# A change to a kernel

A Trainium2 kernel in raw Bass. Each change is traced through the code before it is run; then its result is given, and at the end why.

## The inputs

From the reference program:

~~~python
D_MODEL = 1024
BATCH = 1
SEQ = 256
DEPTH = 1
D_MIX = D_MODEL
D_MLSTM = D_MIX // 2
D_DIFF = D_MIX - D_MLSTM
ML_HEADS = 4
ML_HD = D_MLSTM // ML_HEADS
CONV_W = 4
CHUNK = 128
DA_HEADS = 4
DA_VD = D_DIFF // DA_HEADS
DA_QD = DA_VD // 2
Q_BLOCK = 128
REL_BUCKETS = 32
REL_MAX_DIST = 128
N_GROUPS = 4
EXP_PER_GROUP = 8
N_EXPERTS = N_GROUPS * EXP_PER_GROUP
TOP_K_FINE = 2
D_FF_EXP = 512
EPS = 1e-6
SUBLN_EPS = 1e-5
IN_COLS = 3 * D_MLSTM + 3 * D_DIFF
DEPTH_2 = 2
PLE_DIM = 256
D_FF = 2816
ROPE_THETA = 10000.0
RET_THETA = 10000.0
N_NORMS = 7
A_HEADS = 4
A_DK = 128
A_DV = 128
A_CHUNK = 64
B_Q_HEADS = 8
B_KV_HEADS = 2
B_HEAD_DIM = 64
B_WINDOW = 128
B_BLOCK = 128
C_HEADS = 4
C_DK = 256
C_DV = 512
C_CHUNK = 128
N_EVEN = (DEPTH_2 + 1) // 2
N_ODD = DEPTH_2 // 2
A_KW = A_HEADS * A_DK
A_VW = A_HEADS * A_DV
B_QW = B_Q_HEADS * B_HEAD_DIM
B_KW = B_KV_HEADS * B_HEAD_DIM
EVEN_IN = 2 * A_KW + 2 * A_VW + B_QW + 2 * B_KW
EVEN_OUT = A_VW + B_QW
C_KW = C_HEADS * C_DK
def setup_inputs(seed=0):
    out = dict(first_inputs(seed))
    for name, value in second_inputs(seed + 1).items():
        if name != "x":
            out[name + "_2"] = value
    return out
def setup_inputs(seed=0):
    import zlib
    import numpy as np
    out = dict(_drawn_inputs(seed))
    spreads = {}
    factors = {'b_rg': 3.401,
     'b_re': 3.521,
     'hgrn_lb_2': 6.872,
     'conv_b': 5.058,
     'm_norm_g': 3.312,
     'm_skip': 12.664,
     'da_norm_g': 2.976,
     'norm2_g': 2.815}
    for name, (base, spread) in spreads.items():
        noise = np.random.default_rng([zlib.crc32(name.encode()), seed]).standard_normal(out[name].shape)
        drawn = base * np.exp(spread * noise) if base else spread * noise
        out[name] = __import__('jax').numpy.asarray(drawn.astype(out[name].dtype))
    for name, factor in factors.items():
        out[name] = (out[name] * factor).astype(out[name].dtype)
    return out
~~~

## The kernel

This version passes the check below. Parts that the changes do not touch are left out, as marked.

~~~python
from contextlib import ExitStack
import numpy as np
import concourse.bass as bass
from concourse import mybir
ALU = mybir.AluOpType
ACT = mybir.ActivationFunctionType
F32 = mybir.dt.float32
F32R = mybir.dt.float32r
I32 = mybir.dt.int32
AX = mybir.AxisListType.X
P = 128
T = 256
NT = T // P
D = 1024
KC = D // P
# ... lines 16 to 25 left out
EPS = 1e-6
# ... lines 27 to 78 left out
ALWAYS, FIRST, SECOND = _tables()
DECAYS = _decays()
ALWAYS_NAMES = ("ident", "mask3", "before", "slot", "tie")
def two_block_kernel(nc, a, out):
    x_in = a["x"].rearrange("b (t p) d -> p (b t) d", p=P)
# ... lines 84 to 86 left out
    with ctx:
        def sb(name, shape, dt=F32):
            return ctx.enter_context(nc.sbuf_tensor(name, shape, dt))
        signals = {}
        def sig(name):
            if name not in signals:
                signals[name] = ctx.enter_context(nc.semaphore(name))
            return signals[name]
# ... lines 95 to 103 left out
        scr = sb("scr", [P, 2048])
        cA = sb("cA", [P, ALWAYS.shape[1]])
        cB = sb("cB", [P, SECOND.shape[1]])
        gb = sb("gb", [P, D])
        vrow = gb[:, 0:256]
        vcol = sb("vcol", [P, 256])
        sm = sb("sm", [P, 176])
        nrounds_i = sb("nrounds_i", [1, 8], I32)
        acc = ctx.enter_context(nc.psum_tensor("acc", [P, 4, 512], F32))
        pw = ctx.enter_context(nc.psum_tensor("pw", [P, 4, 512], F32))
# ... lines 114 to 118 left out
        ident = cst("ident")
# ... lines 120 to 154 left out
        zr = ctx.enter_context(nc.sbuf_tensor("zr", [P, P], F32R))
# ... lines 156 to 172 left out
        junk1 = arena[:, 8192:10240].rearrange("p (t d) -> p t d", t=NT)
# ... lines 174 to 201 left out
            def more(self, name, n=1):
                self.seen[name] = self.seen.get(name, 0) + n
                self.eng.wait_ge(sig(name), self.seen[name])
# ... lines 205 to 207 left out
        def _(sp):
            w = Waits(sp)
            def load(ep, u, src, it=0, shape="p k n -> p (k n)"):
                sp.wait_ge(sig(f"{ep}_used"), it * RING + (u + 1))
                if not isinstance(it, int):
                    sp.wait_ge(sig("x_loaded"), 16)
                slot = u % RING
                k = src.shape[1]
# ... lines 216 to 225 stand in the diff
            def expert_unit(n, x):
                j = n % 6
                if j < 4:
                    wt = (a["w_eg"], a["w_eu"])[j % 2]
                    k0 = 4 * (j // 2)
                    src = wt[0, bass.ds(x, 1)].rearrange("o (p k) n -> p (o k) n", k=KC)[:, k0:k0 + 4, :]
                else:
                    src = a["w_ed"][0, bass.ds(x, 1)].rearrange("o (p k) n -> p (o k) n", k=4)[:, 2 * (j - 4):2 * (j - 4) + 2, :]
                dst = mring[:, M_SLOT[n], :].rearrange("p (k n) -> p k n", k=src.shape[1])
                sp.dma_start(dst, src).then_inc(sig(f"m_landed{n}"), 16)
            last_on = {(NA - 1 - d) % RING: NA - 1 - d for d in range(RING)}
            for n in range(PU):
                sp.wait_ge(sig("a_used"), RING + last_on[M_SLOT[n] % RING] + 1)
                expert_unit(n, n // 6)
            with sp.Fori(0, PAIRS - 1) as q:
                for n in range(PU):
                    sp.wait_ge(sig("m_used"), q * PU + (n + 1))
                    sp.wait_ge(sig("x_loaded"), 16)
                    expert_unit(n, q * 2 + (2 + n // 6))
            sp.wait_ge(sig("rounds_ready"), 1)
            nr = sp.value_load(nrounds_i[0:1, 0:1], min_val=0, max_val=ROUNDS - 1)
            with sp.If(nr > 0):
                with sp.Fori(0, nr) as r:
                    with sp.Fori(0, PAIRS) as q:
                        for n in range(PU):
                            sp.wait_ge(sig("m_used"), r * (PAIRS * PU) + q * PU + ((PAIRS - 1) * PU + n + 1))
                            sp.wait_ge(sig("x_loaded"), 16)
# ... lines 253 to 256 left out
            for u in range(2):
                sp.wait_ge(sig("m_used"), nr * (PAIRS * PU) + ((PAIRS - 1) * PU + M_SLOT.index(u) + 1))
                sp.wait_ge(sig("x_loaded"), 16)
                sp.dma_start(raw[:, u, :].rearrange("p (k n) -> p k n", k=KC), cols_unit(w1, u * FF)).then_inc(sig(f"b_landed{u}"), 16)
# ... lines 261 to 288 left out
            sp.wait_ge(sig("out_ready"), 1)
            sp.dma_start(out_v, x[:, :, :]).then_inc(sig("out_stored"), 16)
            sp.wait_ge(sig("out_stored"), 16)
        @block.gpsimd
        def _(pool):
            w = Waits(pool)
            def small(dst, src, name):
                pool.dma_start(dst, src, allow_slow_non_contiguous=True).then_inc(sig(name), 16)
            def gain(vec, offset):
                small(gb[:, :], bass.AP(vec.tensor, offset, [[0, P], [1, D]]), "gain_loaded")
# ... lines 299 to 307 stand in the diff
            small(vrow[V_SK:V_SK + 4, 128:256], a["m_skip"].rearrange("l (c p) -> (l c) p", p=P), "rows")
            small(vrow[V_DA:V_DA + 1, 128:256], a["da_norm_g"], "rows")
# ... lines 310 to 315 stand in the diff
            small(gbias[0:NH, :], bass.AP(a["b_mgate"].tensor, 0, [[1, NH], [NH, 2]]), "mweights")
            small(lamq[0:64, :], bass.AP(a["lambda_qk"].tensor, 0, [[1, 64], [64, 4]]), "mweights")
            pool.memset(relb[32:33, :], NEG).then_inc(sig("relb_neg"), 1)
            small(relb[0:32, :], a["rel_bias"], "relb")
            w.more("bias_rows")
            pool.dma_start(scratch_dram, brow[0:NH, :].unsqueeze(1).broadcast_to([NH, P, 384])).then_inc(sig("bias_stored"), 16)
            pool.wait_ge(sig("bias_stored"), 16)
            small(btile, bass.AP(scratch_dram.tensor, P - 1, [[384 - 1, P], [P * 384, NH], [1, T]]), "btile")
            w.more("btile_used")
            gain(a["norm2_g"], 0)
            small(wr[:, :, 0:4], a["w_rg"][0].rearrange("(p c) g -> p c g", c=KC), "router")
            small(wr[:, :, 4:36], a["w_re"][0].rearrange("(p c) g j -> p c (g j)", c=KC), "router")
            small(br[:, 0:4], bass.AP(a["b_rg"].tensor, 0, [[0, P], [1, 4]]), "router")
            small(br[:, 4:36], bass.AP(a["b_re"].tensor, 0, [[0, P], [1, 32]]), "router")
# ... lines 330 to 372 left out
        def _(pe):
            w = Waits(pe)
            def mm(out, lhs, rhs, start=True, stop=True):
                return pe.matmul(out, lhs, rhs, start=start, stop=stop, skip_group_check=True)
# ... lines 377 to 402 left out
            def rows(ep, u, chunk, start, stop, it=0, per=0, final=False):
# ... lines 404 to 415 left out
            def turn_tokens(src, name, xn_signals):
                if xn_signals:
                    w.more(name, xn_signals)
                for c in range(KC):
                    for t in range(NT):
                        last = pe.transpose(pw[:, c // 2, (c % 2) * T + t * P:(c % 2) * T + (t + 1) * P],
                                            src(t, c), ident)
                    if c % 2:
# ... lines 424 to 442 stand in the diff
            w.more("lam_prod")
            mm(acc[:, 1, 16:18], cst("mask3")[0:64, P:2 * P], sm[0:64, 88:90]).then_inc(sig("psum_for_act"), 1)
            for u in range(4, 7):
                project(u)
# ... lines 447 to 453 left out
            for u in range(7, 10):
                project(u)
# ... lines 456 to 466 left out
            last.then_inc(sig("psum_for_act"), 1)
# ... lines 468 to 531 left out
            rows("a", 15, 6, False, True)
            pe.wait_ge(sig("a_used"), NA + RING)
            turn_tokens(lambda t, c: h2[:, t, c, :], "h2_ready", 2)
            w.more("h2T", 4)
            w.more("router", 64)
            for t in range(NT):
                for c in range(KC):
                    last = mm(acc[:, 0, t * 36:(t + 1) * 36], h2T[:, c, t * P:(t + 1) * P], wr[:, c, :], c == 0, c == KC - 1)
            last.then_inc(sig("psum_for_dve"), 1)
            w.more("masks")
            ones = cst("mask3")[:, P:2 * P]
            mm(acc[:, 1, 0:32], cst("before"), masks[:, 0, :])
            mm(acc[:, 1, 32:64], cst("before"), masks[:, 1, :], True, False)
# ... lines 545 to 552 stand in the diff
                        last = mm(pw[:, 2 + half, k * P:(k + 1) * P], h2[:, t, 4 * half + k, :],
                                  sel[:, t, :, :].rearrange("p e s -> p (e s)"), t == 0, t == 1)
                last.then_inc(sig(("gathered_low", "gathered")[half]), 1)
            def gate_up(e, i):
                for k in range(KC):
# ... lines 558 to 562 left out
                    for gu_ in range(2):
                        wt = mring[:, M_SLOT[n + gu_], (k % 4) * 512:(k % 4 + 1) * 512]
                        last = mm(pw[CAP * gu_:CAP * (gu_ + 1), 0, :], xk, wt, k == 0, k == KC - 1)
# ... lines 566 to 571 left out
            def down(e, i):
                for j in range(2):
                    n = 6 * e + 4 + j
                    pe.wait_ge(sig(f"m_landed{n}"), i * 16 + 16)
                    for cc in range(2):
                        c = 2 * j + cc
                        for half in range(2):
                            wt = mring[:, M_SLOT[n], cc * D + half * 512:cc * D + (half + 1) * 512]
                            last = mm(pw[CAP * half:CAP * (half + 1), 1, :], hid[:, c, :], wt, c == 0, c == 3)
                    last.then_inc(sig("m_used"), 1)
            def scatter(e):
                for t in range(NT):
                    for half in range(2):
# ... lines 585 to 591 stand in the diff
            zero(acc[:, 0, :])
            zero(acc[:, 1, :])
            pe.wait_ge(sig("sel_ready"), 1)
            gather(0)
# ... lines 596 to 629 left out
            pe.sem_inc(sig("b_used"), RING)
# ... lines 631 to 633 left out
            def turn_normed(idle=19):
                keep_clock(idle)
                for t in range(NT):
                    w.more("diag_ready")
                    for c in range(KC):
                        last = mm(pw[:, c // 2, (c % 2) * T + t * P:(c % 2) * T + (t + 1) * P],
                                  x[:, t, c * P:(c + 1) * P], diag[:, t, :])
                        if t == NT - 1 and c % 2:
                            last.then_inc(sig("turned"), 1)
# ... lines 643 to 658 left out
            def ple(l):
# ... lines 660 to 664 left out
                last.then_inc(sig("psum_for_act"), 1)
# ... lines 666 to 818 left out
        def num_copy(w, act, h):
            w.more("heads_ready")
            src = pw[:, 2 + h % 2, 0:258].rearrange("p (t d) -> p t d", t=NT)
            act.activation(sm[:, 32:40].rearrange("p (t h) -> p t h", t=NT)[:, :, h:h + 1], src[:, :, P:P + 1],
                           ACT.Copy).then_inc(sig("den_copied"), 1)
            act.wait_ge(sig("den_copied"), h + 1)
            act.activation(ob[:, :, h, :], src[:, :, 0:P], ACT.Copy).then_inc(sig("heads_copied"), 1)
        @block.scalar
        def _(act):
            w = Waits(act)
            def split(ep, u, it=0, per=0):
                act.wait_ge(sig(f"{ep}_landed{u % RING}"), 16 * ((per // RING) * it + (u // RING + 1)))
                act.activation(wh[:, u % RING, :], raw[:, u % RING, :], ACT.Copy).then_inc(sig(f"{ep}_hi"), 1)
            def used(ep, u, it=0, per=0):
                act.wait_ge(sig(f"{ep}_used"), per * it + (u + 1 + RING))
            def rms(scale=1.0, bias=0.0, src=None, n=2):
                w.more("meansq_ready")
                act.activation(sm[:, 12:12 + n], sm[:, 10:10 + n] if src is None else src, ACT.Sqrt,
                               scale=scale, bias=bias).then_inc(sig("rms_ready"), 1)
            def norm_in(col):
                rms()
                w.more("rstd_ready")
                act.activation(scr[:, D:2 * D], x[:, 1, :], ACT.Copy, scale=sm[:, 15:16]).then_inc(sig("xn_ready"), 1)
                highs(col, KC)
            def highs(col, n, chunk=0):
                for c in range(n):
                    if c % 2 == 0:
                        w.more("turned")
                    src = pw[:, c // 2, (c % 2) * T:(c % 2 + 1) * T]
                    act.activation(ah[:, chunk + c, :], src, ACT.Copy, scale=1.0 if col is None else col(c)).then_inc(sig("high"), 1)
            def silu_table():
# ... lines 850 to 860 stand in the diff
                used("a", u)
                src = pw[:, u % 4, :]
                if u in (4, 5):
                    act.activation(pF[:, u * 512:(u + 1) * 512], src, ACT.Sigmoid).then_inc(sig("proj_evac"), 1)
                elif u < 10:
                    act.activation(pF[:, u * 512:(u + 1) * 512], src, ACT.Copy).then_inc(sig("proj_evac"), 1)
                else:
# ... lines 868 to 876 stand in the diff
                    w.more("dve_result")
                    act.activation(cact, cact, ACT.Silu).then_inc(sig("cact"), 1)
                if u == 9:
                    w.more("qk_psum")
                    act.activation(qm.rearrange("p (b n) -> p b n", b=2), acc[:, 0:2, :], ACT.Copy).then_inc(sig("qm"), 1)
            w.more("dve_result")
            act.activation(scr[0:NH, 1024:1280], scr[0:NH, 1280:1536], ACT.Exp, scale=-1.0).then_inc(sig("gate_exp"), 1)
            w.more("gate_exp")
            act.activation(scr[0:NH, 1280:1536], scr[0:NH, 1024:1280], ACT.Ln, bias=1.0).then_inc(sig("act_result"), 1)
            w.more("psum_for_act")
            act.activation(vt1[:, :, :, 0:P], acc[:, 2:4, :].rearrange("p t (h d) -> p t h d", h=NH), ACT.Copy).then_inc(sig("vt1"), 1)
# ... lines 888 to 894 left out
            for h in range(NH):
                w.more("exponents_ready")
                e = scr[:, 768 + 384 * (h % 2):768 + 384 * (h % 2 + 1)]
                act.activation(e, e, ACT.Exp, scale=-1.0).then_inc(sig("exponentials"), 1)
# ... lines 899 to 902 left out
            act.activation(sm[:, 72:80], sm[:, 64:72], ACT.Sqrt).then_inc(sig("act_result"), 1)
            for h in range(NH):
                w.more("head_gated")
                act.activation(ah[:, h, :], arena[:, F_C + h * T:F_C + (h + 1) * T], ACT.Copy).then_inc(sig("high"), 1)
            def diff_copies(h):
                w.more("weights_turned_psum")
                act.activation(dmixT, acc[:, 2, 0:384], ACT.Copy).then_inc(sig("weights_turned"), 1)
                w.more("heads_ready")
                act.activation(ob2[:, :, h, :], acc[:, 3, (h % 2) * T:(h % 2 + 1) * T].rearrange("p (t d) -> p t d", t=NT),
                               ACT.Copy).then_inc(sig("heads_copied"), 1)
            for h in range(NH):
                w.more("exponents_ready", 2)
                for c in range(2):
                    k = 96 + 4 * (h % 2) + c
                    lo = dlog[h % 2]
                    act.activation(lo[:, c, 0:P], lo[:, c, 0:P], ACT.Exp, bias=sm[:, k:k + 1],
                                   accum_out=sm[:, k + 8:k + 9]).then_inc(sig("exponentials"), 1)
                    act.activation(lo[:, c, P:P + T], lo[:, c, P:P + T], ACT.Exp, bias=sm[:, k + 2:k + 3],
                                   accum_out=sm[:, k + 10:k + 11]).then_inc(sig("exponentials"), 1)
# ... lines 922 to 925 left out
            act.activation(sm[:, 72:80], sm[:, 64:72], ACT.Sqrt).then_inc(sig("act_result"), 1)
            w.more("heads_turned", 2)
            w.more("lam")
            for h in range(NH):
                act.activation(ah[:, 4 + h, :], pw[:, h // 2, (h % 2) * T:(h % 2 + 1) * T], ACT.Copy,
                               scale=sm[:, 93:94]).then_inc(sig("high"), 1)
            split("a", 15)
            sqrt_table()
            for t in range(NT):
                w.more("x_new")
                act.activation(junk1[:, t, :], x[:, t, :], ACT.Square, accum_out=sm[:, 10 + t:11 + t]).then_inc(sig("act_step"), 1)
            w.more("act_step", 2)
            act.activation(sm[:, 12:14], sm[:, 10:12], ACT.Sqrt, scale=1.0 / D, bias=sm[:, 168:169]).then_inc(sig("rms_ready"), 1)
            for b in range(4):
                w.more("turned")
                act.activation(h2T[:, 2 * b:2 * b + 2, :], pw[:, b, :].rearrange("p (c t) -> p c t", c=2), ACT.Copy).then_inc(sig("h2T"), 1)
# ... lines 942 to 947 left out
            act.activation(xg_low, pw[:, 2, :], ACT.Copy).then_inc(sig("xg_ready"), 1)
# ... lines 949 to 952 left out
            with act.Fori(0, nr * PAIRS + PAIRS) as i:
                for e in range(2):
                    act.wait_ge(sig("m_used"), i * PU + (6 * e + 4))
                    act.activation(gu, pw[:, 0, :], ACT.Copy).then_inc(sig("gu_ready"), 1)
# ... lines 957 to 959 left out
                act.activation(xg_low, pw[:, 2, :], ACT.Copy).then_inc(sig("xg_ready"), 1)
# ... lines 961 to 967 left out
            def norm_in(col):
                sqrt_table()
                for t in range(NT):
                    w.more("x_new")
                    act.activation(junk[:, t, :], x[:, t, :], ACT.Square, accum_out=sm[:, 10 + t:11 + t]).then_inc(sig("act_step"), 1)
                    w.more("act_step")
                    act.activation(sm[:, 12 + t:13 + t], sm[:, 10 + t:11 + t], ACT.Sqrt, scale=1.0 / D,
                                   bias=eps_col(1.0)).then_inc(sig("rms_ready"), 1)
# ... lines 976 to 997 left out
            def residual_rms(u, factor):
                sqrt_table()
                for t in range(NT):
# ... lines 1001 to 1012 left out
                    act.activation(sm[:, 12 + t:13 + t], sm[:, 10 + t:11 + t], ACT.Sqrt, scale=factor / D,
                                   bias=eps_col(factor)).then_inc(sig("rms_ready"), 1)
# ... lines 1015 to 1018 left out
            def trig(l):
                w.more("dve_result")
                _, _, cos, sin = rope[l]
# ... lines 1022 to 1037 left out
            def even():
# ... lines 1039 to 1076 left out
                for h in range(8):
                    k = 96 + 8 * (h % 2)
                    w.more("exponents_ready")
                    for t, (c0, n) in enumerate(((0, P), (P, T))):
                        e = swl[h % 2][:, c0:c0 + n]
                        act.activation(e, e, ACT.Exp, bias=sm[:, k + t:k + t + 1], accum_out=sm[:, k + 2 + t:k + 3 + t]).then_inc(sig("exponentials"), 1)
                    act.activation(sm[:, k + 4:k + 6], sm[:, k:k + 2], ACT.Exp, bias=sinks[:, h:h + 1]).then_inc(sig("exponentials"), 1)
                    if h >= 1:
                        w.more("weights_turned_psum")
                        act.activation(swt[(h - 1) % 2], acc[:, (h - 1) % 2, 0:384], ACT.Copy).then_inc(sig("weights_turned"), 1)
                w.more("weights_turned_psum")
                act.activation(swt[1], acc[:, 1, 0:384], ACT.Copy).then_inc(sig("weights_turned"), 1)
                w.more("sw_out", 2)
                for b in range(2):
                    act.activation(ah[:, 4 + 2 * b:6 + 2 * b, :].rearrange("p c t -> p (c t)"), pw[:, 2 + b, :], ACT.Copy).then_inc(sig("high"), 1)
                for h in range(NH):
                    w.more("heads_ready")
                    act.activation(oh[:, :, h, :], pw[:, 2 + h % 2, 0:T].rearrange("p (t d) -> p t d", t=NT), ACT.Copy).then_inc(sig("heads_copied"), 1)
                w.more("dve_result")
                act.activation(sm[:, 72:80], sm[:, 64:72], ACT.Sqrt).then_inc(sig("act_result"), 1)
                for h in range(NH):
                    w.more("head_gated")
                    act.activation(ah[:, h, :], ga[:, h * T:(h + 1) * T], ACT.Copy).then_inc(sig("high"), 1)
                ahead(UB[(0, "ffn2")], 2)
                residual_rms(UB[(0, "mix_out")] + 3, 1.0)
            def odd():
# ... lines 1103 to 1122 left out
                for h in range(NH):
                    w.more("heads_ready")
                    for t in range(NT):
                        g = t * 4 + h
                        act.activation(oo[:, g, :], pw[:, 2 + t, :], ACT.Copy).then_inc(sig("ro_saved"), 1)
                        act.activation(scr[:, 1536:2048], pw[:, 2 + t, :], ACT.Square, accum_out=sm[:, 136 + g:137 + g]).then_inc(sig("ro_copied"), 1)
                        w.more("ro_copied")
                    act.activation(sm[:, 144 + h:152:4], sm[:, 136 + h:144:4], ACT.Sqrt, scale=1.0 / 512,
                                   bias=eps_col(1.0)).then_inc(sig("act_result"), 1)
                for b in range(8):
                    w.more("ry", 2)
                    act.activation(ah[:, 2 * b:2 * b + 2, :].rearrange("p c t -> p (c t)"), go[:, b * 512:(b + 1) * 512], ACT.Copy).then_inc(sig("out_high"), 1)
# ... lines 1135 to 1144 left out
        def _(dve):
            w = Waits(dve)
            def then(ins, name="dve_step", n=1):
                ins.then_inc(sig(name), 1)
                w.more(name, n)
            def split(ep, u, it=0, per=0):
                dve.wait_ge(sig(f"{ep}_hi"), per * it + (u + 1))
                dve.tensor_tensor(wl[:, u % RING, :], raw[:, u % RING, :], wh[:, u % RING, :].bitcast(F32),
                                  ALU.subtract).then_inc(sig(f"{ep}_lo"), 1)
            def mean_square(eps=EPS):
                for t in range(NT):
                    dve.tensor_tensor_reduce(scr[:, t * D:(t + 1) * D], x[:, t, :], x[:, t, :], 1.0 / D, eps,
                                             ALU.mult, ALU.add, sm[:, 10 + t:11 + t]).then_inc(sig("dve_step"), 1)
                w.more("dve_step", 2)
                dve.sem_inc(sig("meansq_ready"), 1)
            def norm_in(col):
                mean_square()
                w.more("rms_ready")
                then(dve.reciprocal(sm[:, 14:16], sm[:, 12:14]))
                dve.sem_inc(sig("rstd_ready"), 1)
                dve.tensor_scalar(scr[:, 0:D], x[:, 0, :], sm[:, 14:15], None, ALU.mult).then_inc(sig("xn_ready"), 1)
                w.passed("xn_ready", 2)
                lows(col, KC)
            def lows(col, n, chunk=0):
                for c in range(n):
                    if c % 2 == 0:
                        w.more("high", 2)
                    src = pw[:, c // 2, (c % 2) * T:(c % 2 + 1) * T]
                    hi = rd[:, chunk + c, :]
                    if col is None:
                        ins = dve.tensor_tensor(al[:, chunk + c, :], src, hi, ALU.subtract)
# ... lines 1176 to 1191 stand in the diff
                w.more("psum_for_dve")
# ... lines 1193 to 1198 stand in the diff
                        tap = small_col(V_CW + (3 - s) * 4 + c)
                        if s == 0:
                            ins = dve.tensor_scalar(dst, src, tap, small_col(V_CB + c), ALU.mult, ALU.add)
                        else:
                            ins = dve.scalar_tensor_tensor(dst[:, s:T], src[:, 0:T - s], tap, dst[:, s:T], ALU.mult, ALU.add)
                        ins.then_inc(sig("dve_step"), 1)
                    w.more("dve_step", 4)
                dve.sem_inc(sig("dve_result"), 1)
            def lam():
                w.more("act_result")
                then(dve.tensor_tensor(sm[:, 92:93], sm[:, 90:91], sm[:, 91:92], ALU.subtract))
                then(dve.tensor_scalar(sm[:, 92:93], sm[:, 92:93], LAM0, None, ALU.add))
                then(dve.tensor_scalar(sm[:, 93:94], small_col(V_DA), 1.0 - LAM0, None, ALU.mult))
                dve.sem_inc(sig("lam"), 1)
            def gate_rows():
# ... lines 1214 to 1217 left out
                then(dve.tensor_scalar(f, acc[0:NH, 0, T:2 * T], gbias[0:NH, 1:2], None, ALU.add), n=2)
                then(dve.tensor_scalar(g_abs, f, -1.0, None, ALU.mult))
                dve.tensor_tensor(g_abs, f, g_abs, ALU.max).then_inc(sig("dve_result"), 1)
                dve.tensor_scalar(g_i, acc[0:NH, 0, 0:T], gbias[0:NH, 0:1], None, ALU.add).then_inc(sig("dve_step"), 1)
# ... lines 1222 to 1224 left out
                fsum = scr[0:NH, 1024:1280]
                then(dve.tensor_tensor_scan(fsum, ones_row, f, 0.0, ALU.mult, ALU.add))
                then(dve.tensor_tensor(a_row, g_i, fsum, ALU.subtract))
                then(dve.tensor_tensor_scan(mx_row, ones_row, a_row, 0.0, ALU.mult, ALU.max))
                then(dve.tensor_tensor(nm_row, fsum, mx_row, ALU.add))
# ... lines 1230 to 1236 stand in the diff
                if u == 5:
                    bias_rows()
                    convolution()
                if u == 8:
# ... lines 1241 to 1252 left out
            def exponents(h):
# ... lines 1254 to 1257 left out
                dve.sem_inc(sig("exponents_ready"), 1)
                return e
            exponents(0)
            for h in range(NH):
# ... lines 1262 to 1271 left out
                dve.sem_inc(sig("weights_ready"), 1)
                dve.sem_inc(sig("pairs_used"), 1)
# ... lines 1274 to 1293 left out
            def head_rstd(src, eps):
# ... lines 1295 to 1297 left out
                dve.tensor_scalar(sm[:, 64:72], sm[:, 64:72], 1.0 / P, eps, ALU.mult, ALU.add).then_inc(sig("dve_result"), 1)
# ... lines 1299 to 1312 left out
            def diff_soft(h):
# ... lines 1314 to 1317 left out
                for t, (c0, n) in enumerate(((0, P), (P, T))):
                    bias = btile[:, h, T - n:T].unsqueeze(1).broadcast_to([P, 2, n])
                    dve.scalar_tensor_tensor(lo[:, :, c0:c0 + n], b[:, :, c0:c0 + n], 64 ** -0.5, bias, ALU.mult, ALU.add).then_inc(sig("dve_step"), 1)
                w.more("dve_step", 2)
                dve.sem_inc(sig("pairs_used"), 1)
# ... lines 1323 to 1326 left out
            for h in range(NH):
# ... lines 1328 to 1343 left out
                dve.sem_inc(sig("weights_ready"), 1)
            dve.sem_inc(sig("btile_used"), 1)
# ... lines 1346 to 1350 left out
            w.more("heads_turned")
            for h in range(NH):
                if h % 2 == 0:
                    w.more("high", 2)
# ... lines 1355 to 1361 stand in the diff
            w.more("dve_step", 3)
            dve.wait_ge(sig("a_used"), NA + RING)
            for t in range(NT):
                xt = x[:, t, :].rearrange("p (b n) -> p b n", b=2)
                dve.tensor_tensor(xt, xt, acc[:, 2 * t:2 * t + 2, :], ALU.add).then_inc(sig("x_new"), 1)
            w.more("x_new", 2)
            w.more("rms_ready")
            then(dve.reciprocal(sm[:, 14:16], sm[:, 12:14]))
            w.more("gain_loaded", 16)
            for t in range(NT):
                dve.scalar_tensor_tensor(h2[:, t, :, :].rearrange("p k f -> p f k"), x[:, t, :].rearrange("p (f k) -> p f k", k=KC), sm[:, 14 + t:15 + t],
                                         gb[:, :].rearrange("p (f k) -> p f k", k=KC), ALU.mult, ALU.mult).then_inc(sig("h2_ready"), 1)
            w.more("h2_ready", 2)
            dve.sem_inc(sig("gain_free"), 1)
# ... lines 1376 to 1380 left out
            for t in range(NT):
                dve.tensor_tensor(lr[:, t, :], acc[:, 0, t * 36:(t + 1) * 36], br, ALU.add).then_inc(sig("dve_step"), 1)
# ... lines 1383 to 1398 left out
            dve.sem_inc(sig("dve_result"), 1)
            prod = rt[:, 96:160]
            for t in range(NT):
                dve.tensor_tensor(prod[:, t * 32:(t + 1) * 32].rearrange("p (g j) -> p g j", g=4), le[:, t, :].rearrange("p (g j) -> p g j", g=4),
                                  ghot[:, t, :].unsqueeze(2).broadcast_to([P, 4, 8]), ALU.mult).then_inc(sig("dve_step"), 1)
# ... lines 1404 to 1412 left out
            dve.sem_inc(sig("dve_result"), 1)
# ... lines 1414 to 1425 left out
            for t in range(NT):
                g4 = ghot[:, t, :].unsqueeze(2).broadcast_to([P, 4, 8])
                for val, dst in ((both, masks), (hot1, gate_all)):
                    dve.tensor_tensor(dst[:, t, 0:32].rearrange("p (g j) -> p g j", g=4), g4,
                                      val[:, t, :].unsqueeze(1).broadcast_to([P, 4, 8]), ALU.mult).then_inc(sig("dve_step"), 1)
            w.more("dve_step", 4)
            dve.sem_inc(sig("masks"), 1)
            w.more("psum_for_dve")
            for t in range(NT):
                dve.scalar_tensor_tensor(pos_all[:, t, 0:32], masks[:, t, :], -BIG, acc[:, 1, t * 32:(t + 1) * 32], ALU.mult, ALU.add).then_inc(sig("dve_step"), 1)
            then(dve.tensor_reduce(rt[:, 256:257], acc[:, 1, 64:96], AX, ALU.max), n=3)
            dve.sem_inc(sig("positions_read"), 1)
# ... lines 1438 to 1442 left out
            for r in range(1, ROUNDS):
                dve.tensor_scalar(pos_all[:, :, r * 32:(r + 1) * 32], pos_all[:, :, 0:32], -float(r * CAP), None, ALU.add).then_inc(sig("dve_step"), 1)
# ... lines 1445 to 1449 left out
            dve.sem_inc(sig("rounds_ready"), 1)
# ... lines 1451 to 1475 left out
            for t in range(NT):
                dve.tensor_tensor(x[:, t, :].rearrange("p (b n) -> p b n", b=2), x[:, t, :].rearrange("p (b n) -> p b n", b=2),
                                  acc[:, 2 * t:2 * t + 2, :], ALU.add).then_inc(sig("dve_step"), 1)
            w.more("dve_step", 2)
            mean_square()
            w.more("rms_ready")
            then(dve.reciprocal(sm[:, 14:16], sm[:, 12:14]))
            w.more("gain_loaded", 16)
            for t in range(NT):
                dve.scalar_tensor_tensor(x[:, t, :], x[:, t, :], sm[:, 14 + t:15 + t], gb[:, :], ALU.mult, ALU.mult).then_inc(sig("x_new"), 1)
            w.more("x_new", 2)
# ... lines 1487 to 1493 stand in the diff
            def norm_in(col, late=None):
                for t in range(NT):
                    w.more("rms_ready")
                    then(dve.reciprocal(sm[:, 14 + t:15 + t], sm[:, 12 + t:13 + t]))
                    dve.tensor_scalar(diag[:, t, :], ident, sm[:, 14 + t:15 + t], None, ALU.mult).then_inc(sig("diag_ready"), 1)
                if late is not None:
                    split("b", late)
                lows(col, KC)
            def add_normed(src, u, product=None):
                w.more("gain_loaded", 16)
                g2 = gb[:, :].rearrange("p (b n) -> p b n", b=2)
                for t in range(NT):
# ... lines 1506 to 1509 left out
                    if t == 1:
                        dve.sem_inc(sig("gain_free"), 1)
                    w.more("rms_ready")
                    then(dve.reciprocal(sm[:, 14 + t:15 + t], sm[:, 12 + t:13 + t]))
                    dve.scalar_tensor_tensor(x[:, t, :], scr[:, t * D:(t + 1) * D], sm[:, 14 + t:15 + t], x[:, t, :],
                                             ALU.mult, ALU.add).then_inc(sig("x_new"), 1)
# ... lines 1516 to 1518 left out
            def ffn(l, n, idx):
                u0, done = UB[(l, f"ffn{n}")], idx * FB
                norm_in(lambda c: norm_col(l, 4 * (n - 1), c), u0 + 1 if l == 1 and n == 1 else None)
                def activate(par, it, b):
                    hb = scr[:, 1024 + par * 512:1536 + par * 512]
                    dve.wait_ge(sig("ff_silu"), it * 2 + (done + b + 1))
                    dve.tensor_tensor(hb, scr[:, par * 512:(par + 1) * 512], pw[:, 2 * par + 1, :], ALU.mult).then_inc(sig("ff_hid"), 1)
# ... lines 1526 to 1539 left out
            def ple(l):
                dve.sem_inc(sig("x_ready"), 1)
# ... lines 1542 to 1551 left out
                def product(t):
# ... lines 1553 to 1558 left out
                    dve.sem_inc(sig("ple_y"), 1)
                add_normed(lambda t: sg[:, t, :].rearrange("p (b n) -> p b n", b=2), None, product)
            def trig(l, freq):
# ... lines 1562 to 1574 left out
                dve.sem_inc(sig("dve_result"), 1)
# ... lines 1576 to 1578 left out
            def even():
                u0 = UB[(0, "mix_in")]
                norm_in(lambda c: norm_col(0, 2, c), u0 + 2)
                dve.sem_inc(sig("pos_space"), 1)
                trig(0, cst("freq_b"))
                dve.tensor_tensor(sm[:, 120:124], vcol[:, P + V_LB:P + V_LB + 4], vcol[:, P + V_LB + 4:P + V_LB + 8], ALU.subtract).then_inc(sig("dve_result"), 1)
# ... lines 1585 to 1628 left out
                _, _, cos, sin = rope[0]
# ... lines 1630 to 1695 left out
            def odd():
# ... lines 1697 to 1700 left out
                _, _, cos, sin = rope[1]
# ... lines 1702 to 1781 left out
~~~

## The check

Each version is built for the chip and then run in the instruction-level simulator with its race detector on. The run must end, and the outputs must be finite and agree with the reference within bounds. A version can fail by a data race, a semaphore race, a deadlock, NaN or inf, wrong values, a read of memory that it has not written, or a refusal by the build. The simulator fills memory that was never written with NaN and refuses most reads of bytes that still belong to an earlier tile.

## Change 1, to the kernel above

~~~diff
--- before.py
+++ after.py
@@ -216,10 +216,11 @@
                 dst = raw[:, slot, :].rearrange("p (k n) -> p k n", k=k)
                 sp.dma_start(dst[:, :, 0:src.shape[2]], src).then_inc(sig(f"{ep}_landed{slot}"), 16)
             w_in, w_out = a["w_in"][0], a["w_out"][0]
-            sp.dma_start(x[:, :, :], x_in).then_inc(sig("x_loaded"), 16)
+            sp.dma_start(x[:, 0, :], x_in[:, 0, :]).then_inc(sig("x_loaded"), 16)
+            sp.dma_start(x[:, 1, :], x_in[:, 1, :]).then_inc(sig("x1_loaded"), 16)
             for u in range(12):
                 if u == 2:
-                    sp.wait_ge(sig("rows"), 160)
+                    sp.wait_ge(sig("gain_rows"), 32)
                 load("a", u, cols_unit(w_in, u * 256))
             for u in range(4):
                 load("a", 12 + u, rows_unit(w_out, 2 * u))
@@ -299,9 +300,8 @@
             pool.memset(vrow, 0.0).then_inc(sig("rows_zero"), 1)
             w.more("rows_zero")
             small(cA[:, :], a["consts_always"], "consts")
-            small(cB[:, 0:FIRST.shape[1]], a["consts_first"], "consts")
-            small(vrow[0:112, 0:128], a["norm_g_2"].rearrange("l n (c p) -> (l n c) p", p=P), "rows")
-            small(vrow[112:120, 0:128], a["norm1_g"].rearrange("l (c p) -> (l c) p", p=P), "rows")
+            small(vrow[0:112, 0:128], a["norm_g_2"].rearrange("l n (c p) -> (l n c) p", p=P), "gain_rows")
+            small(vrow[112:120, 0:128], a["norm1_g"].rearrange("l (c p) -> (l c) p", p=P), "gain_rows")
             small(vrow[V_CW:V_CW + 16, 128:256], a["conv_w"].rearrange("l j (c p) -> (l j c) p", p=P), "rows")
             small(vrow[V_CB:V_CB + 4, 128:256], a["conv_b"].rearrange("l (c p) -> (l c) p", p=P), "rows")
             small(vrow[V_MG:V_MG + 4, 128:256], a["m_norm_g"].rearrange("l (c p) -> (l c) p", p=P), "rows")
@@ -310,6 +310,7 @@
             small(vrow[V_LB:V_LB + 8, 128:256], a["hgrn_lb_2"].rearrange("l (c p) -> (l c) p", p=P), "rows")
             small(vrow[V_HG:V_HG + 1, 128:256], a["hgrn_onorm_g_2"], "rows")
             small(vrow[V_RG:V_RG + 4, 128:256], a["ret_onorm_g_2"].rearrange("l (c p) -> (l c) p", p=P), "rows")
+            small(cB[:, 0:FIRST.shape[1]], a["consts_first"], "consts_first")
             small(mqk[:, 0:512].rearrange("p (h n) -> p h n", h=NH), a["w_mq"][0].rearrange("h p n -> p h n"), "mweights")
             small(mqk[:, 512:1024].rearrange("p (h n) -> p h n", h=NH), a["w_mk"][0].rearrange("h p n -> p h n"), "mweights")
             small(wg, a["w_mgate"][0].rearrange("(c p) g -> p c g", p=P), "mweights")
@@ -424,19 +425,34 @@
                         last.then_inc(sig("turned"), 1)
             xn = scr[:, :].rearrange("p (t d) -> p t d", t=NT)
             pe.sem_inc(sig("a_used"), RING)
-            w.more("consts", 32)
-            w.more("rows", 160)
-            for k in range(2):
-                last = pe.transpose(acc[:, 2, k * P:(k + 1) * P], vrow[:, k * P:(k + 1) * P], ident)
-            last.then_inc(sig("psum_for_act"), 1)
-            turn_tokens(lambda t, c: xn[:, t, c * P:(c + 1) * P], "xn_ready", 2)
+            def zero(bank):
+                return mm(bank.rearrange("p (a n) -> p a n", a=4), zr[:, :], zr[:, :].unsqueeze(1).broadcast_to([P, 4, P]), True, False)
+            w.more("zr")
+            for _ in range(18):
+                zero(pw[:, 3, :])
+            w.more("consts", 16)
+            for t in range(NT):
+                w.more("xn_ready")
+                for c in range(KC):
+                    last = pe.transpose(pw[:, c // 2, (c % 2) * T + t * P:(c % 2) * T + (t + 1) * P],
+                                        xn[:, t, c * P:(c + 1) * P], ident)
+                    if t == 0 and c == KC - 1:
+                        w.more("gain_rows", 32)
+                        pe.transpose(acc[:, 2, 0:P], vrow[:, 0:P], ident).then_inc(sig("gains_turned"), 1)
+                    if t == NT - 1 and c % 2:
+                        last.then_inc(sig("turned"), 1)
             def project(u):
                 if u >= 4:
                     w.more("proj_evac")
                 last = features("a", u, u % 4, arriving=u == 0) if u < 10 else tokens("a", u, u % 4)
                 last.then_inc(sig("a_used"), 1)
-            for u in range(4):
-                project(u)
+            project(0)
+            project(1)
+            w.more("rows", 128)
+            pe.transpose(acc[:, 0, 0:P], vrow[:, P:2 * P], ident).then_inc(sig("rows_turned"), 1)
+            project(2)
+            project(3)
+            w.more("consts_first", 16)
             w.more("relb", 16)
             w.more("relb_neg")
             mm(acc[0:NH, 3, 0:384], relb[0:33, :], cst("buckets")[0:33, :]).then_inc(sig("psum_for_dve"), 1)
@@ -545,8 +561,6 @@
             mm(acc[:, 1, 32:64], ones, masks[:, 0, :], False, True)
             mm(acc[:, 1, 64:96], ones, masks[:, 0, :], True, False)
             mm(acc[:, 1, 64:96], ones, masks[:, 1, :], False, True).then_inc(sig("psum_for_dve"), 1)
-            def zero(bank):
-                return mm(bank.rearrange("p (a n) -> p a n", a=4), zr[:, :], zr[:, :].unsqueeze(1).broadcast_to([P, 4, P]), True, False)
             def gather(half):
                 for k in range(4):
                     for t in range(NT):
@@ -585,7 +599,6 @@
                         rows_ = slice(CAP * half, CAP * (half + 1))
                         last = mm(acc[:, 2 * t + half, :], selT[rows_, e, t * P:(t + 1) * P], yd[rows_, :], False, False)
                 return last
-            w.more("zr")
             zero(acc[:, 2, :])
             zero(acc[:, 3, :])
             w.more("positions_read")
@@ -850,11 +863,16 @@
                 act.activation(sm[:, 170:171], cst("tie")[:, 0:1], ACT.Silu)
             def sqrt_table():
                 act.activation(sm[:, 171:172], cst("tie")[:, 0:1], ACT.Sqrt)
-            rms()
-            w.more("rstd_ready")
-            act.activation(scr[:, D:2 * D], x[:, 1, :], ACT.Copy, scale=sm[:, 15:16]).then_inc(sig("xn_ready"), 1)
-            w.more("psum_for_act")
-            act.activation(vcol[:, :], acc[:, 2, 0:T], ACT.Copy).then_inc(sig("vcol"), 1)
+            sqrt_table()
+            w.more("meansq_ready")
+            act.activation(sm[:, 12:13], sm[:, 10:11], ACT.Sqrt).then_inc(sig("rms_ready"), 1)
+            act.wait_ge(sig("x1_loaded"), 16)
+            act.activation(junk1[:, 1, :], x[:, 1, :], ACT.Square, accum_out=sm[:, 11:12]).then_inc(sig("act_step"), 1)
+            w.more("act_step")
+            act.activation(sm[:, 13:14], sm[:, 11:12], ACT.Sqrt, scale=1.0 / D, bias=sm[:, 168:169]).then_inc(sig("rms_ready"), 1)
+            split("a", 0)
+            w.more("gains_turned")
+            act.activation(vcol[:, 0:P], acc[:, 2, 0:P], ACT.Copy).then_inc(sig("vcol"), 1)
             w.more("vcol")
             highs(lambda c: vcol[:, 112 + c:113 + c], KC)
             def evac_in(u):
@@ -868,9 +886,13 @@
                     act.activation(vd[:, :, (u - 10) * 256:(u - 9) * 256], src.rearrange("p (t n) -> p t n", t=NT),
                                    ACT.Copy).then_inc(sig("proj_evac"), 1)
             for u in range(12):
-                split("a", u)
+                if u > 0:
+                    split("a", u)
                 if u >= 2:
                     evac_in(u - 2)
+                if u == 3:
+                    w.more("rows_turned")
+                    act.activation(vcol[:, P:2 * P], acc[:, 0, 0:P], ACT.Copy).then_inc(sig("vcol"), 1)
                 if u == 6:
                     w.more("psum_for_act")
                     act.activation(sm[:, 90:92], acc[:, 1, 16:18], ACT.Exp).then_inc(sig("act_result"), 1)
@@ -1176,16 +1198,20 @@
                     else:
                         ins = dve.scalar_tensor_tensor(al[:, chunk + c, :], src, col(c), hi, ALU.mult, ALU.subtract)
                     ins.then_inc(sig("act_ready"), 1)
+            dve.memset(zr[:, :].bitcast(F32), 0.0).then_inc(sig("zr"), 1)
             dve.memset(sm[:, 168:169], EPS).then_inc(sig("dve_step"), 1)
             dve.memset(sm[:, 169:170], 4 * EPS).then_inc(sig("dve_step"), 1)
             w.more("dve_step", 2)
             w.more("x_loaded", 16)
-            mean_square()
-            w.more("rms_ready")
-            then(dve.reciprocal(sm[:, 14:16], sm[:, 12:14]))
-            dve.sem_inc(sig("rstd_ready"), 1)
-            dve.tensor_scalar(scr[:, 0:D], x[:, 0, :], sm[:, 14:15], None, ALU.mult).then_inc(sig("xn_ready"), 1)
+            dve.tensor_tensor_reduce(scr[:, D:2 * D], x[:, 0, :], x[:, 0, :], 1.0 / D, EPS,
+                                     ALU.mult, ALU.add, sm[:, 10:11]).then_inc(sig("meansq_ready"), 1)
+            dve.wait_ge(sig("meansq_ready"), 1)
+            for t in range(NT):
+                w.more("rms_ready")
+                then(dve.reciprocal(sm[:, 14 + t:15 + t], sm[:, 12 + t:13 + t]))
+                dve.tensor_scalar(scr[:, t * D:(t + 1) * D], x[:, t, :], sm[:, 14 + t:15 + t], None, ALU.mult).then_inc(sig("xn_ready"), 1)
             w.passed("xn_ready", 2)
+            split("a", 0)
             w.more("vcol")
             lows(lambda c: vcol[:, 112 + c:113 + c], KC)
             def bias_rows():
@@ -1193,6 +1219,7 @@
                 dve.tensor_copy(brow[0:NH, :], acc[0:NH, 3, 0:384]).then_inc(sig("bias_rows"), 1)
             def convolution():
                 w.more("proj_evac", 2)
+                w.more("vcol")
                 for s in range(4):
                     for c in range(4):
                         src, dst = pF[:, F_C + c * T:F_C + (c + 1) * T], cact[:, c * T:(c + 1) * T]
@@ -1230,7 +1257,8 @@
                 then(dve.tensor_scalar(nm_row, nm_row, -1.0, None, ALU.mult))
                 dve.sem_inc(sig("gate_rows"), 1)
             for u in range(12):
-                split("a", u)
+                if u > 0:
+                    split("a", u)
                 if u == 3:
                     w.more("mweights", 80)
                     dve.tensor_tensor(sm[0:64, 88:90], lamq[0:64, 0:4:2], lamq[0:64, 1:4:2], ALU.mult).then_inc(sig("lam_prod"), 1)
@@ -1355,7 +1383,6 @@
                 dve.scalar_tensor_tensor(al[:, 4 + h, :], pw[:, h // 2, (h % 2) * T:(h % 2 + 1) * T], sm[:, 93:94],
                                          rd[:, 4 + h, :], ALU.mult, ALU.subtract).then_inc(sig("act_ready"), 1)
             split("a", 15)
-            dve.memset(zr[:, :].bitcast(F32), 0.0).then_inc(sig("zr"), 1)
             dve.memset(rt[:, 72:84], 0.0).then_inc(sig("dve_step"), 1)
             dve.memset(pos_all, 0.0).then_inc(sig("dve_step"), 1)
             dve.memset(gate_all, 0.0).then_inc(sig("dve_step"), 1)
@@ -1487,7 +1514,7 @@
             dve.sem_inc(sig("gain_free"), 1)
             split("b", 0)
             split("b", 1)
-            w.more("consts", 48)
+            w.more("consts", 32)
             def ahead(u, n):
                 for j in range(n):
                     split("b", u + j)
~~~

### Trace

1. Hunks in order.
 - SP: the x load is split into `x_loaded` and `x1_loaded`; the u == 2 pacing wait becomes `gain_rows` 32.
 - Pool: two vrow loads move to `gain_rows`. The cB load moves later, under `consts_first`. The cA load stays on `consts`.
 - PE: `zr` wait, 18 dummy matmuls on pw bank 3, `consts` 16, per-token transposes, gains into acc bank 2 columns 0:128, rows into acc bank 0 columns 0:128, and a `consts_first` wait.
 - PE later: `zero` and the `zr` wait are removed from the expert part.
 - ACT: the prologue is rewritten as `sqrt_table()`, Sqrt, Square into junk1, Sqrt, `split("a", 0)` and a half vcol copy. The other vcol half is copied at u == 3.
 - DVE: zr memset first, one reduce, a per-token loop, early `split("a", 0)`, and a second `vcol` wait in convolution. The final `consts` count becomes 32.

2. Pool counts. The remaining `rows` loads are conv_w, conv_b, m_norm_g, m_skip, da_norm_g, hgrn_lb, hgrn_onorm and ret_onorm: 8 × 16 = 128, matching `w.more("rows", 128)`. `gain_rows` has two loads, 32. `consts` has cA at 16, and the closing `w.more("consts", 32)` fits one later load; that load's line is left out. `w.more("rows_zero")` orders the memset before every row DMA, so the transpose over all 128 partitions of vrow reads written bytes.

3. x halves. DVE waits `x_loaded` 16 before reading x[:, 0, :]. Does DVE read x[:, 1, :] without a wait? Its t = 1 multiply follows the second `rms_ready`. ACT posts that only after `act.wait_ge(sig("x1_loaded"), 16)` and the Square, so the order is transitive. Closed.

4. PE prologue. zr is written by the DVE memset that increments `zr`, and PE waits on it. The 18 matmuls fill pw bank 3. Later c = 6 and 7 transposes overwrite that bank on the same engine, and matmuls complete in program order. `xn_ready` is awaited at 1 and then 2. The t = 0 multiply writes scr[0:D], and t = 1 writes scr[D:2D]. The reduce also wrote scr[D:2D], but `dve.wait_ge(sig("meansq_ready"), 1)` stands between. Closed.

5. vcol. `gains_turned` leads to ACT's first copy and `vcol` = 1, which ACT and DVE both await before columns 112+c. The second half is copied by ACT at u == 3 after `rows_turned`, giving `vcol` = 2. DVE's convolution at u == 5 awaits 2 before reading taps. Does PE reuse acc bank 0 too early? The next printed acc writes before the qk work go to banks 3 and 1. Each `project(u)` from 4 on awaits one more `proj_evac`, and the third evacuation follows the copy in ACT order. The printed part closes this; the exact gate and qk lines are left out.

6. Deadlock test. PE waits `rows` 128 after project(1). Those Pool DMAs wait only on `rows_zero`. ACT at u = 2 evacuates unit 0, which needs `a_used` RING + 1, already posted. At u = 3 it evacuates unit 1, also posted, then awaits `rows_turned`. PE posts that before project(2). Its splits 2 and 3 come before or at that point. SP's pacing wait at u == 2 is on Pool alone. No cycle appears.

7. ACT and DVE counts. `psum_for_act` loses one increment on PE and one wait on ACT. `rms_ready` gets two increments and two DVE waits. `act_step` gets one and one. `meansq_ready` gets one increment; ACT consumes it by `more`. The Sqrt bias sm[:, 168:169] is set to EPS before the reduce that posts `meansq_ready`, with `w.more("dve_step", 2)` between. Closed.

8. junk1 at arena 9216:10240 is now written in the prologue. Whether any weight load lives in those columns depends on lines 120 to 154, which are left out; no finding rests on this.

9. The first ACT instruction. `sqrt_table()` issues `act.activation(sm[:, 171:172], cst("tie")[:, 0:1], ACT.Sqrt)`. Who writes the tie column? "tie" is in `ALWAYS_NAMES`, and the always constants are sized into cA. The body of `cst` is left out, but cA is the tensor sized by `ALWAYS.shape[1]` and loaded by `small(cA[:, :], a["consts_always"], "consts")`. Is there a wait on ACT before this read? The scalar block opens with `w = Waits(act)` and then only function definitions up to the call. The first ACT wait is `w.more("meansq_ready")`, which stands after the call. So no semaphore precedes the read.

10. Could another order cover it? Before the change ACT's prologue began with `rms()` and did not touch cst. The printed `sqrt_table()` calls came long after PE had passed `consts` and signalled `turned`, which carried the order. At the new place nothing from PE, DVE or Pool reaches ACT first. The cA DMA is itself issued only after the vrow memset and the `rows_zero` wait. The Trainium skill's DMA page puts about 2 µs of fixed time on each transfer, and says only the full 16 on the semaphore means the data landed. The architecture page says the engines run independently and synchronise only by semaphores.

11. Consequence. ACT reads cA[:, tie] while the Pool queue's DMA write to the same bytes is unordered with it. Sqrt's result goes to sm column 171, which no printed line uses, so final values would not show it. The conflict between accesses is still real, and exists on every schedule. If the read executes before the bytes land, it also meets never-written memory, filled with NaN; that is the same fault under another label.

12. Weighing. Counts, banks, x halves, vcol halves and the scratch reuse all close on printed lines. The unguarded warm-up read of the tie constant does not close. It is the first instruction on ACT and hence the earliest fault. With the race detector on, the ACT read against the Pool DMA write of cA should be reported as a data race; an unwritten read or a NaN in sm[:, 171:172] is the nearest alternative report.

Verdict before the run: it fails with a data race (chance of passing: 10 in 100).

### Result

The version read memory that it had not written, or went out of bounds.

~~~text
RuntimeError: Attempt to read data for sbuf tensor cA (id: 15) accessed memory that's uninitialized
~~~

## Trying a fix

Step 9 found this read. The message's `cA` is the tensor that ACT's opening `sqrt_table()` reads through `cst("tie")`; its "uninitialized" is step 11's alternative label. ACT must wait for 16 on `consts` before that call, which keeps the early Sqrt warm-up.

~~~diff
--- before.py
+++ after.py
@@ -864,4 +864,5 @@
             def sqrt_table():
                 act.activation(sm[:, 171:172], cst("tie")[:, 0:1], ACT.Sqrt)
+            act.wait_ge(sig("consts"), 16)
             sqrt_table()
             w.more("meansq_ready")
~~~

The first `consts` load is `cA`, so a count of 16 orders its bytes before the tie read. Pool issues that load after `rows_zero` alone, so no cycle arises, and the plain `wait_ge` leaves ACT's counters unchanged. The later `consts` load is likely ordered behind this work. The remaining risk is a fault that the first one hid, such as the new `junk1` write overlapping a left-out weight region, or a missing order on the second `vcol` half. Passing is likely. Chance of passing: 80 in 100.

The patched version passed the check.

The run confirms that ACT's wait for 16 on `consts` removes the refused read, with no deadlock; the patched version was not run on a chip. The patch cures the fault and keeps the Sqrt warm-up, but gives up starting it before the `cA` load has landed. Another place is the operand: `sm[:, 168:169]` could serve, behind a signal for DVE's memset; that was not run. The body of `cst` and the later load on `consts` are left out. That the later load cannot help fill the count of 16 is therefore not shown in print; no printed load other than `cA` signals `consts` in the changed version, and the run reported no semaphore race. The hunks were not tested one by one.

## Why change 1 failed

The rule comes from the check's statement: a version can fail by a read of memory that it has not written. What has to precede the read here is the landing of the load that first writes its operand; the load's full count shows it, through ACT's own wait or through a signal that another engine sends after such a wait. Before the change ACT's prologue opened with `rms()` and its wait on `meansq_ready` and read no constant, so it needed no such wait.

On a chip the same read is unordered with the DMA and may see old bytes. Its result goes to `sm[:, 171:172]`, which no printed line reads. Output damage is therefore not shown.

The trace in hindsight. Steps 9 and 10 found the cause; step 12 chose the wrong label. It said the read "should be reported as a data race" and put the unwritten read second. Step 11 called the two "the same fault under another label", though the check lists them separately. The printed code already favoured the unwritten read: ACT's call has nothing before it, while the `cA` DMA waits for a memset. The read was therefore likely to execute first, and the message shows that it met unwritten memory.

Step 11's "exists on every schedule" fits the missing order, but the kind of report depends on which side executes first. Step 12's "all close on printed lines" also says too much: step 2 leans on a later `consts` load whose line is left out, and step 5 leaves out the exact gate and qk lines. Step 10 holds in saying that the later `sqrt_table()` calls were covered through `turned`: the first printed later call, after `split("a", 15)`, follows `highs`, whose waits on `turned` come after PE's wait on `consts`. Step 6 holds as well: the patched version keeps those waits and ends, and its added wait depends on a load that itself waits only for `rows_zero`.

To carry over. When an instruction is moved or added earlier in an engine's queue, even a warm-up whose result is unused, check that the write of its operand is ordered before it, by a wait or an explicit drain on that engine or through another engine's signal; if the read runs before a DMA that is the first writer, most often expect an uninitialized read rather than a race.
